# Reordered weight stream and step plan for the attention half, with earlier activation-table loads and earlier routing inside the expert turns

A Trainium2 kernel in raw Bass, reviewed for correctness before it was run.

## The reference

~~~python
import math
import jax, jax.numpy as jnp
from jax import lax
import numpy as np
D_MODEL = 1024
BATCH = 1
SEQ = 256
DEPTH = 1
HEAD_DIM = 64
N_HEADS = D_MODEL // HEAD_DIM
MOBA_HEADS = N_HEADS // 2
DIL_HEADS = N_HEADS - MOBA_HEADS
MOBA_WIDTH = MOBA_HEADS * HEAD_DIM
DIL_WIDTH = DIL_HEADS * HEAD_DIM
MIX_WIDTH = MOBA_WIDTH + DIL_WIDTH
IN_WIDTH = 3 * MIX_WIDTH
MOBA_BLOCK = 256
MOBA_TOPK = 3
MOBA_Q_CHUNK = 32
DIL_PAIRS = ((128, 1), (512, 4), (2048, 16))
DIL_BLOCK = 128
REL_BUCKETS = 32
REL_MAX_EXACT = 16
REL_MAX_DIST = 2048
PEER_HEADS = 8
PEER_N_KEYS = 128
PEER_N_EXPERTS = PEER_N_KEYS * PEER_N_KEYS
PEER_TOPK = 16
PEER_DK = 128
PEER_CHUNK = 128
DEEPNORM_ALPHA = (2 * DEPTH) ** 0.25
DEEPNORM_BETA = (8 * DEPTH) ** -0.25
LN_EPS = 1e-5
NEG_INF = -1e30
kernel_name = "hybrid_moba_dilated_peer_block"
def layer_norm(x, g, b):
    xf = x.astype(jnp.float32)
    mu = xf.mean(-1, keepdims=True)
    var = jnp.square(xf - mu).mean(-1, keepdims=True)
    return ((xf - mu) * lax.rsqrt(var + LN_EPS) * g + b).astype(x.dtype)
def rms_norm(x, g):
    xf = x.astype(jnp.float32)
    return (xf * lax.rsqrt(jnp.square(xf).mean(-1, keepdims=True) + LN_EPS) * g).astype(x.dtype)
def t5_bucket(dist):
    n = jnp.maximum(dist, 0)
    nf = jnp.maximum(n, 1).astype(jnp.float32)
    large = REL_MAX_EXACT + (jnp.log(nf / REL_MAX_EXACT) / math.log(REL_MAX_DIST / REL_MAX_EXACT)
                             * (REL_BUCKETS - REL_MAX_EXACT)).astype(jnp.int32)
    large = jnp.minimum(large, REL_BUCKETS - 1)
    return jnp.where(n < REL_MAX_EXACT, n, large)
def moba_attention(q, k, v, bias_tab):
    B, H, S, hd = q.shape
    nb = -(-S // MOBA_BLOCK)
    Sp = nb * MOBA_BLOCK
    pad = ((0, 0), (0, 0), (0, Sp - S), (0, 0))
    kp, vp = jnp.pad(k, pad), jnp.pad(v, pad)
    kblk = kp.reshape(B, H, nb, MOBA_BLOCK, hd)
    vblk = vp.reshape(B, H, nb, MOBA_BLOCK, hd)
    kmean = kblk.astype(jnp.float32).mean(3)
    qblk = jnp.arange(S) // MOBA_BLOCK
    gate = jnp.einsum('bhsd,bhnd->bhsn', q.astype(jnp.float32), kmean)
    past = jnp.arange(nb)[None, :] < qblk[:, None]
    gate = jnp.where(past, gate, -jnp.inf)
    k_sel = min(MOBA_TOPK, nb)
    _, sel = lax.top_k(gate, k_sel)
    sel_valid = jnp.arange(k_sel)[None, :] < qblk[:, None]
    scale = hd ** -0.5
    bi = jnp.arange(B)[:, None, None, None]
    hi = jnp.arange(H)[None, :, None, None]
    hi5 = jnp.arange(H)[None, :, None, None, None]
    def chunk(ci):
        t0 = ci * MOBA_Q_CHUNK
        qc = lax.dynamic_slice_in_dim(q, t0, MOBA_Q_CHUNK, 2)
        selc = lax.dynamic_slice_in_dim(sel, t0, MOBA_Q_CHUNK, 2)
        validc = lax.dynamic_slice_in_dim(sel_valid, t0, MOBA_Q_CHUNK, 0)
        qpos = t0 + jnp.arange(MOBA_Q_CHUNK)
        ks = kblk[bi, hi, selc]
        vs = vblk[bi, hi, selc]
        l_sel = jnp.einsum('bhqd,bhqkjd->bhqkj', qc, ks).astype(jnp.float32) * scale
        kpos_sel = selc[..., None] * MOBA_BLOCK + jnp.arange(MOBA_BLOCK)
        l_sel = l_sel + bias_tab[hi5, t5_bucket(qpos[:, None, None] - kpos_sel)]
        l_sel = jnp.where(validc[None, None, :, :, None], l_sel, NEG_INF)
        own0 = (t0 // MOBA_BLOCK) * MOBA_BLOCK
        ko = lax.dynamic_slice_in_dim(kp, own0, MOBA_BLOCK, 2)
        vo = lax.dynamic_slice_in_dim(vp, own0, MOBA_BLOCK, 2)
        dist = qpos[:, None] - (own0 + jnp.arange(MOBA_BLOCK))[None, :]
        l_own = jnp.einsum('bhqd,bhjd->bhqj', qc, ko).astype(jnp.float32) * scale
        l_own = jnp.where(dist >= 0, l_own + bias_tab[:, t5_bucket(dist)], NEG_INF)
        n_sel = k_sel * MOBA_BLOCK
        p = jax.nn.softmax(jnp.concatenate(
            [l_sel.reshape(B, H, MOBA_Q_CHUNK, n_sel), l_own], -1), axis=-1).astype(v.dtype)
        p_sel = p[..., :n_sel].reshape(B, H, MOBA_Q_CHUNK, k_sel, MOBA_BLOCK)
        return (jnp.einsum('bhqkj,bhqkjd->bhqd', p_sel, vs)
                + jnp.einsum('bhqj,bhjd->bhqd', p[..., n_sel:], vo))
    outs = lax.map(chunk, jnp.arange(S // MOBA_Q_CHUNK))
    return outs.transpose(1, 2, 0, 3, 4).reshape(B, H, S, hd)
def dilated_branch(q, k, v, bias_tab, window, dil):
    B, H, S, hd = q.shape
    L = S // dil
    nblk = -(-L // DIL_BLOCK)
    Lp = nblk * DIL_BLOCK
    def to_blocks(a):
        a = a.reshape(B, H, L, dil, hd).transpose(0, 1, 3, 2, 4)
        a = jnp.pad(a, ((0, 0), (0, 0), (0, 0), (0, Lp - L), (0, 0)))
        return a.reshape(B, H, dil, nblk, DIL_BLOCK, hd)
    qb, kb, vb = to_blocks(q), to_blocks(k), to_blocks(v)
    pad_prev = ((0, 0), (0, 0), (0, 0), (1, 0), (0, 0), (0, 0))
    k2 = jnp.concatenate([jnp.pad(kb, pad_prev)[:, :, :, :-1], kb], axis=4)
    v2 = jnp.concatenate([jnp.pad(vb, pad_prev)[:, :, :, :-1], vb], axis=4)
    logits = jnp.einsum('bhrnqd,bhrnkd->bhrnqk', qb, k2).astype(jnp.float32) * hd ** -0.5
    i = jnp.arange(DIL_BLOCK)[:, None]
    j = jnp.arange(2 * DIL_BLOCK)[None, :]
    off = DIL_BLOCK + i - j
    band = (off >= 0) & (off <= window // dil)
    has_prev = (jnp.arange(nblk)[:, None, None] > 0) | (j[None] >= DIL_BLOCK)
    mask = band[None] & has_prev
    bias = bias_tab[:, t5_bucket(off * dil)]
    logits = jnp.where(mask, logits + bias[:, None, None], NEG_INF)
    lse = jax.nn.logsumexp(logits, axis=-1)
    p = jnp.exp(logits - lse[..., None]).astype(v.dtype)
    o = jnp.einsum('bhrnqk,bhrnkd->bhrnqd', p, v2)
    o = o.reshape(B, H, dil, Lp, hd)[:, :, :, :L].transpose(0, 1, 3, 2, 4).reshape(B, H, S, hd)
    lse = lse.reshape(B, H, dil, Lp)[..., :L].transpose(0, 1, 3, 2).reshape(B, H, S)
    return o, lse
def dilated_attention(q, k, v, bias_tab):
    outs, lses = [], []
    for window, dil in DIL_PAIRS:
        o, l = dilated_branch(q, k, v, bias_tab, window, dil)
        outs.append(o)
        lses.append(l)
    wts = jax.nn.softmax(jnp.stack(lses, 0), axis=0)
    out = jnp.einsum('nbhs,nbhsd->bhsd', wts, jnp.stack(outs, 0).astype(jnp.float32))
    return out.astype(q.dtype)
def peer_ffn(h, w_q, sub_keys, u_tab, v_tab):
    B, S, D = h.shape
    T = B * S
    xt = h.reshape(T, D)
    q = (xt @ w_q).reshape(T, PEER_HEADS, PEER_DK)
    half = PEER_DK // 2
    s1 = jnp.einsum('thd,nd->thn', q[..., :half], sub_keys[0]).astype(jnp.float32)
    s2 = jnp.einsum('thd,nd->thn', q[..., half:], sub_keys[1]).astype(jnp.float32)
    v1, i1 = lax.top_k(s1, PEER_TOPK)
    v2, i2 = lax.top_k(s2, PEER_TOPK)
    cand = (v1[..., :, None] + v2[..., None, :]).reshape(T, PEER_HEADS, PEER_TOPK * PEER_TOPK)
    vals, pos = lax.top_k(cand, PEER_TOPK)
    e = (jnp.take_along_axis(i1, pos // PEER_TOPK, -1) * PEER_N_KEYS
         + jnp.take_along_axis(i2, pos % PEER_TOPK, -1))
    g = jax.nn.softmax(vals, axis=-1).astype(h.dtype)
    nc = T // PEER_CHUNK
    def chunk(args):
        xc, ec, gc = args
        pre = jnp.einsum('cd,chkd->chk', xc, u_tab[ec])
        a = jax.nn.gelu(pre, approximate=False) * gc
        return jnp.einsum('chk,chkd->cd', a, v_tab[ec])
    out = lax.map(chunk, (xt.reshape(nc, PEER_CHUNK, D),
                          e.reshape(nc, PEER_CHUNK, PEER_HEADS, PEER_TOPK),
                          g.reshape(nc, PEER_CHUNK, PEER_HEADS, PEER_TOPK)))
    return out.reshape(B, S, D)
def setup_inputs(seed: int = 0) -> dict:
    key = jax.random.key(seed)
    ks = jax.random.split(key, 17)
    f32 = jnp.float32
    def nrm(k, shape, s):
        return jax.random.normal(k, shape, f32) * s
    beta = DEEPNORM_BETA
    col_scale = jnp.concatenate([
        jnp.ones((2 * MOBA_WIDTH,), f32), jnp.full((MOBA_WIDTH,), beta, f32),
        jnp.ones((2 * DIL_WIDTH,), f32), jnp.full((DIL_WIDTH,), beta, f32)])
    return {
        "x": nrm(ks[0], (BATCH, SEQ, D_MODEL), 1.0),
        "c": nrm(ks[1], (BATCH, D_MODEL), 1.0),
        "w_ada": nrm(ks[2], (DEPTH, D_MODEL, 6 * D_MODEL), 0.2 * D_MODEL ** -0.5),
        "b_ada": nrm(ks[3], (DEPTH, 6 * D_MODEL), 0.01),
        "w_in": nrm(ks[4], (DEPTH, D_MODEL, IN_WIDTH), D_MODEL ** -0.5) * col_scale,
        "rel_bias": nrm(ks[5], (N_HEADS, REL_BUCKETS), 0.2),
        "gn_moba": 1.0 + nrm(ks[6], (DEPTH, MOBA_WIDTH), 0.02),
        "gn_dil": 1.0 + nrm(ks[7], (DEPTH, DIL_WIDTH), 0.02),
        "w_out": nrm(ks[8], (DEPTH, MIX_WIDTH, D_MODEL), beta * MIX_WIDTH ** -0.5),
        "ln1_g": 1.0 + nrm(ks[9], (DEPTH, D_MODEL), 0.02),
        "ln1_b": nrm(ks[10], (DEPTH, D_MODEL), 0.02),
        "w_q_peer": nrm(ks[11], (DEPTH, D_MODEL, PEER_HEADS * PEER_DK), D_MODEL ** -0.5),
        "sub_keys": nrm(ks[12], (DEPTH, 2, PEER_N_KEYS, PEER_DK // 2), (PEER_DK // 2) ** -0.5),
        "peer_u": nrm(ks[13], (DEPTH, PEER_N_EXPERTS, D_MODEL), beta * D_MODEL ** -0.5),
        "peer_v": nrm(ks[14], (DEPTH, PEER_N_EXPERTS, D_MODEL), beta),
        "ln2_g": 1.0 + nrm(ks[15], (DEPTH, D_MODEL), 0.02),
        "ln2_b": nrm(ks[16], (DEPTH, D_MODEL), 0.02),
    }
def reference(x, c, w_ada, b_ada, w_in, rel_bias, gn_moba, gn_dil, w_out, ln1_g, ln1_b,
              w_q_peer, sub_keys, peer_u, peer_v, ln2_g, ln2_b):
    B, S, D = x.shape
    bias_moba = rel_bias[:MOBA_HEADS]
    bias_dil = rel_bias[MOBA_HEADS:]
    c_act = jax.nn.silu(c)
    def heads(a, n):
        return a.reshape(B, S, n, HEAD_DIM).transpose(0, 2, 1, 3)
    for l in range(DEPTH):
        mod = c_act @ w_ada[l] + b_ada[l]
        sh1, sc1, g1, sh2, sc2, g2 = [m[:, None, :] for m in jnp.split(mod, 6, axis=-1)]
        h = x * (1 + sc1) + sh1
        proj = h @ w_in[l]
        qa, ka, va, qb, kb, vb = jnp.split(
            proj, np.cumsum([MOBA_WIDTH] * 3 + [DIL_WIDTH] * 2).tolist(), axis=-1)
        ya = moba_attention(heads(qa, MOBA_HEADS), heads(ka, MOBA_HEADS), heads(va, MOBA_HEADS), bias_moba)
        yb = dilated_attention(heads(qb, DIL_HEADS), heads(kb, DIL_HEADS), heads(vb, DIL_HEADS), bias_dil)
        ya = rms_norm(ya.transpose(0, 2, 1, 3).reshape(B, S, MOBA_WIDTH), gn_moba[l])
        yb = rms_norm(yb.transpose(0, 2, 1, 3).reshape(B, S, DIL_WIDTH), gn_dil[l])
        y = jnp.concatenate([ya, yb], axis=-1) @ w_out[l]
        x = layer_norm(DEEPNORM_ALPHA * x + (1 + g1) * y, ln1_g[l], ln1_b[l])
        h2 = x * (1 + sc2) + sh2
        f = peer_ffn(h2, w_q_peer[l], sub_keys[l], peer_u[l], peer_v[l])
        x = layer_norm(DEEPNORM_ALPHA * x + (1 + g2) * f, ln2_g[l], ln2_b[l])
    return x
_drawn_inputs = setup_inputs
def setup_inputs(seed=0):
    import zlib
    import numpy as np
    out = dict(_drawn_inputs(seed))
    spreads = {}
    factors = {'gn_moba': 11.416, 'gn_dil': 12.071, 'ln2_g': 8.351, 'ln2_b': 8.225}
    for name, (base, spread) in spreads.items():
        noise = np.random.default_rng([zlib.crc32(name.encode()), seed]).standard_normal(out[name].shape)
        drawn = base * np.exp(spread * noise) if base else spread * noise
        out[name] = __import__('jax').numpy.asarray(drawn.astype(out[name].dtype))
    for name, factor in factors.items():
        out[name] = (out[name] * factor).astype(out[name].dtype)
    return out
~~~

## The kernel before

This version passed the check below.

Parts that the change does not touch are left out, as marked.

~~~python
import math
from contextlib import ExitStack
import numpy as np
import concourse.bass as bass
from concourse import mybir
F32 = mybir.dt.float32
I32 = mybir.dt.int32
U32 = mybir.dt.uint32
ALU = mybir.AluOpType
ACT = mybir.ActivationFunctionType
AX = mybir.AxisListType
P = 128
D = 1024
T = 256
NT = T // P
KC = D // P
HD = 64
NH = 16
CH = 512
BUCKETS = 32
ROW = 384
MASKED = -1e30
ALPHA = 2.0 ** 0.25
EPS = 1e-5
SCALE = HD ** -0.5
PH = 8
NK = 128
TOPK = 16
SLOTS = PH * TOPK
PAIR = 2 * TOPK
TURNS = SLOTS // PAIR
RING = 8
WRING = 4
TAKEN = -3e38
DIAGS = 4
STREAM = [("ada", 0), ("ada", 1), ("ada", 2), ("ada", 3), ("in", 0), ("in", 1), ("ada", 4), ("in", 2), ("ada", 5),
          ("in", 3), ("ada", 6), ("ada", 7), ("in", 4), ("ada", 8), ("ada", 9), ("in", 5), ("ada", 10), ("ada", 11),
          ("out", 0), ("out", 1), ("q", 0), ("q", 1)]
G1, SH2, SC2, G2 = range(4)
UNITS = [(0, 0, 0, 0), (0, 0, 1, 0), (1, 0, 0, 0), (0, 1, 0, 0), (0, 1, 1, 0), (1, 0, 0, 1), (1, 0, 1, 0), (1, 0, 1, 1),
         (1, 1, 0, 0), (1, 1, 0, 1), (1, 1, 1, 0), (1, 1, 1, 1)]
PLAN = (
    [("bias",)] + [("wsum", c) for c in range(4)] + [("modc",), ("qk", 0, 0), ("qk", 0, 1), ("qk", 1, 0), ("qk", 1, 1)]
    + [("tflip", j) for j in range(4)]
    + [("S", 0), ("wsum", 4), ("modrow", 0), ("S", 1), ("v", 0, 0), ("Tr", 0), ("v", 0, 1), ("wsum", 5), ("modrow", 1),
       ("PV", 0), ("Tr", 1), ("S", 2), ("qk", 2, 0), ("wsum", 6), ("PV", 1), ("modrow", 2), ("Tr", 2), ("qk", 2, 1),
       ("wsum", 7), ("PV", 2), ("modrow", 3), ("qk", 3, 0), ("wsum", 8), ("modrow", 4), ("qk", 3, 1), ("wsum", 9)]
    + [("tflip", j) for j in range(4, 8)]
    + [("modrow", 5), ("S", 3), ("S", 4), ("v", 1, 0), ("Tr", 3), ("S", 5), ("v", 1, 1), ("wsum", 10), ("PV", 3), ("Tr", 4),
       ("modrow", 6), ("S", 6), ("PV", 4), ("Tr", 5), ("ny", 0), ("S", 7), ("PV", 5), ("Tr", 6), ("S", 8), ("yT", 0, 0),
       ("yT", 0, 1), ("PV", 6), ("Tr", 7), ("S", 9), ("wo", 0, 0), ("PV", 7), ("Tr", 8), ("S", 10), ("wo", 0, 1),
       ("PV", 8), ("Tr", 9), ("wsum", 11), ("ln1a", 0), ("S", 11), ("modrow", 7), ("PV", 9), ("Tr", 10), ("rows2",),
       ("ln1b", 0), ("PV", 10), ("Tr", 11), ("hT", 0, 0), ("hT", 0, 1), ("PV", 11), ("q", 0, 0), ("ny", 1),
       ("s", 0, 0, 0), ("s", 0, 0, 1), ("yT", 1, 0), ("yT", 1, 1), ("q", 0, 1), ("wo", 1, 0), ("route", 0), ("free", 0),
       ("wo", 1, 1), ("free", 1), ("ln1a", 1), ("ln1b", 1), ("q", 0, 2), ("q", 0, 3), ("s", 0, 1, 0), ("s", 0, 1, 1),
       ("hT", 1, 0), ("hT", 1, 1), ("s", 0, 2, 0), ("s", 0, 2, 1), ("s", 0, 3, 0), ("s", 0, 3, 1), ("route", 1),
       ("q", 1, 0), ("q", 1, 1), ("q", 1, 2), ("q", 1, 3)]
    + [("s", 1, i, z) for i in range(4) for z in range(2)]
)
for _m in range(8):
    PLAN.insert(PLAN.index(("modrow", _m)) + 3, ("madd", _m))
CHUNK = {key: n for n, key in enumerate(STREAM)}
STEP_BANKS = 6
NO_FILL = ("ny", "ln1a", "ln1b", "route", "rows2", "madd", "wsum", "free")
FILLS = [s for s in PLAN if s[0] not in NO_FILL]
LATE = [("wo", 1, 0), ("wo", 1, 1)]
PLACE = {s: (n % STEP_BANKS, n // STEP_BANKS) for n, s in enumerate(s for s in FILLS if s not in LATE)}
PLACE |= {s: (STEP_BANKS + n, 0) for n, s in enumerate(LATE)}
def unit_heads(u):
    t, g, par, half = UNITS[u]
    b0, n = (0, 4) if t == 0 else (2 * half, 2)
    return b0, n, 8 * g + 4 * par + b0
class Steps:
    def __init__(self, eng, sem):
        self.eng, self.sem, self.n = eng, sem, 0
    def then(self, ins):
        ins.then_inc(self.sem, 1)
        self.n = self.n + 1
    def settle(self):
        self.eng.wait_ge(self.sem, self.n)
    def settle_here(self, gate):
        self.settle()
        self.eng.sem_inc(gate, 1)
def build(nc, A, out):
    ctx = ExitStack()
    with ctx:
        def sb(name, shape, dt=F32):
            return ctx.enter_context(nc.sbuf_tensor(name, shape, dt))
        def sem(name):
            return ctx.enter_context(nc.semaphore(name))
# ... lines 91 to 95 left out
        hT_yT = sb("hT_yT", [P, KC * T])
        hT = hT_yT[:].rearrange("p (k t) -> p k t", k=KC)
        yT = hT_yT[:].rearrange("p (t k c) -> p t k c", t=NT, k=KC)
        x = sb("x", [P, NT, D])
        QT_h2T = sb("QT_h2T", [P, KC * T])
        QT = QT_h2T[:].rearrange("p (b t) -> p b t", b=KC)
        h2T = QT_h2T[:].rearrange("p (t k c) -> p t k c", t=NT, k=KC)
        KT_qT = sb("KT_qT", [P, KC * T])
        KT = KT_qT[:].rearrange("p (b t) -> p b t", b=KC)
# ... lines 105 to 107 left out
        hankel = H_s[:].rearrange("p (h k) -> p h k", h=NH)
        scores = H_s[:].rearrange("p (t h z n) -> p t h z n", t=NT, h=PH, z=2)
        T_h2 = sb("T_h2", [P, NH * T])
        toep = T_h2[:].rearrange("p (h k) -> p h k", h=NH)
        h2 = T_h2[:, 0:NT * D].rearrange("p (t c) -> p t c", t=NT)
        mod = sb("mod", [P, 4, D])
        lnw = sb("lnw", [P, 4, D])
        acc = sb("acc", [P, 4, CH])
        prob = sb("prob", [P, 2, CH])
        probT = sb("probT", [P, 2, CH])
        onehot = probT[0:BUCKETS, 0, 0:ROW]
        maskrow = probT[0:NH, 1, 0:ROW]
        biasrow = prob[0:NH, 0, 0:ROW]
        relT = sb("relT", [BUCKETS, NH])
        consts = sb("consts", [P, 2 * P + TOPK])
        ident, flip, iota = consts[:, 0:P], consts[:, P:2 * P], consts[:, 2 * P:2 * P + TOPK]
        ones = sb("ones", [P, P])
        zeros = sb("zeros", [P, P])
        cin = sb("cin", [P, KC])
        ctanh = sb("ctanh", [P, KC])
        cact = sb("cact", [P, KC])
        badac = sb("badac", [P, 2 * KC])
        modc = sb("modc", [P, 2 * KC])
        gn = sb("gn", [P, KC])
        skT = sb("skT", [P, NK])
        epsc = sb("epsc", [P, 1])
        negmax = sb("negmax", [P, len(UNITS), 4])
        psum_p = sb("psum_p", [P, len(UNITS), 4])
        prec = sb("prec", [P, len(UNITS), 4])
        ystat = sb("ystat", [P, NT, 3, 2])
        lnst = sb("lnst", [P, 2 * NT, 6])
        junk = sb("junk", [P, D], mybir.dt.bfloat16)
        diag = sb("diag", [P, DIAGS, P])
        swork = sb("swork", [P, 2, 2, NK])
        v16 = sb("v16", [P, 2, TOPK])
        i16 = sb("i16", [P, 2, TOPK], U32)
        cand = acc[:, 2, :].rearrange("p (i n) -> p i n", i=2)
        best = sb("best", [P, TOPK])
        pos = sb("pos", [P, TOPK], U32)
        pij = sb("pij", [P, 2, TOPK], U32)
        eq = acc[:, 3, :].rearrange("p (z k n) -> p z k n", z=2, k=TOPK)
        eij = sb("eij", [P, 2, TOPK])
        esum = sb("esum", [P, TOPK])
        bdiff = sb("bdiff", [P, TOPK])
        bexp = sb("bexp", [P, TOPK])
        bsum = sb("bsum", [P, 2])
        e_all = sb("e_all", [P, NT * SLOTS], I32)
        g_all = sb("g_all", [P, NT * SLOTS])
        pre = sb("pre", [P, PAIR])
        gel = sb("gel", [P, PAIR])
        idx = sb("idx", [P, 2, TOPK], I32)
        bank = [ctx.enter_context(nc.psum_tensor(f"bank{i}", [P, CH], F32))[:] for i in range(STEP_BANKS)]
        fsum = ctx.enter_context(nc.psum_tensor("fsum", [P, 2, CH], F32))
        bank += [fsum[:, 0, :], fsum[:, 1, :]]
        bank_full = [sem(f"bank_full{i}") for i in range(len(bank))]
        bank_free = [sem(f"bank_free{i}") for i in range(len(bank))]
# ... lines 164 to 195 left out
        def chunk_used(eng, key):
            m, c = key
            if m == "ada":
                eng.wait_ge(acc_ready, c + 1)
            elif m == "in":
                filled(eng, (("qk", 0, 1), ("qk", 1, 1), ("v", 0, 1), ("qk", 2, 1), ("qk", 3, 1), ("v", 1, 1))[c])
            else:
                raise ValueError("nothing follows this chunk")
        block = ctx.enter_context(nc.Block())
        @block.sync
        def _(sp):
# ... lines 207 to 211 left out
            def load(n):
                if n >= WRING:
                    chunk_used(sp, STREAM[n - WRING])
                sp.dma_start(wring[:, n % WRING], A["w"][n].rearrange("p (k n) -> p k n", k=KC)).then_inc(w_in[n % WRING], 16)
            load(0)
# ... lines 217 to 224 left out
            sp.wait_ge(biasrow_out, 16)
            shifts = bass.AP(A["scratch"].tensor, 0, [[1, P], [ROW, NH], [1, T]])
            sp.dma_start(hankel, shifts).then_inc(hankel_in, 16)
            for n in range(WRING + 2, len(STREAM)):
                load(n)
                if n == 7:
# ... lines 231 to 240 left out
            sp.wait_ge(out_done, 16 * NT)
        @block.tensor
        def _(pe):
            def open_bank(step):
# ... lines 245 to 248 left out
            def product(dst, lhs, rhs, n=KC):
                for k in range(n):
                    last = nc.tensor.matmul(dst, lhs(k), rhs(k), start=(k == 0), stop=(k == n - 1))
                return last
            for step in PLAN:
                kind = step[0]
# ... lines 255 to 257 left out
                if kind == "bias":
                    pe.wait_ge(bias_in, 48)
                    nc.tensor.matmul(dst[0:NH, 0:ROW], relT[:], onehot, start=True, stop=True).then_inc(full, 1)
                elif kind == "modc":
                    pe.wait_ge(set_ready, 1)
                    for c in range(4):
                        pe.wait_ge(acc_ready, c + 1)
                        for j in range(4):
                            last = nc.tensor.matmul(dst[:, 4 * c + j:4 * c + j + 1], acc[:, c, P * j:P * j + P],
                                                    ones[:, 0:1], start=True, stop=True)
                    last.then_inc(full, 1)
                elif kind == "qk":
                    c, i = step[1:]
                    key = ("in", (0, 1, 3, 4)[c])
                    w = chunk(pe, key)
                    pe.wait_ge(hT_ready, 1)
                    for j in range(2):
                        last = product(dst[:, T * j:T * j + T], lambda k: w[:, k, P * (2 * i + j):P * (2 * i + j) + P],
                                       lambda k: hT[:, k, :])
                    last.then_inc(full, 1)
                elif kind == "v":
                    g, t = step[1:]
                    w = chunk(pe, ("in", 2 + 3 * g))
                    product(dst[:], lambda k: hT[:, k, P * t:P * t + P], lambda k: w[:, k, :]).then_inc(full, 1)
                elif kind == "tflip":
                    pe.wait_ge(consts_in, 16)
                    pe.wait_ge(hankel_in, 16)
                    nc.tensor.matmul(dst[:], flip, H_s[:, CH * step[1]:CH * step[1] + CH], start=True, stop=True).then_inc(full, 1)
                elif kind == "modrow":
                    pe.wait_ge(set_ready, 1)
                    pe.wait_ge(acc_ready, step[1] + 5)
                    nc.tensor.matmul(dst[:], ones[:], acc[:, step[1] % 4, :], start=True, stop=True).then_inc(full, 1)
                elif kind == "S":
                    t, g, par, half = UNITS[step[1]]
                    b0, n, _ = unit_heads(step[1])
                    for i in range(2):
                        settle_bank(pe, ("qk", 2 * g, i))
                        settle_bank(pe, ("qk", 2 * g + 1, i))
                    r = slice(HD * par, HD * par + HD)
                    keys = P * (t + 1)
                    for j in range(n):
                        last = nc.tensor.matmul(dst[:, keys * j:keys * j + keys], QT[r, 4 * g + b0 + j, P * t:P * t + P],
                                                KT[r, 4 * g + b0 + j, 0:keys], start=True, stop=True)
                    last.then_inc(full, 1)
                elif kind == "Tr":
                    pe.wait_ge(exp_ready, step[1] + 1)
                    pe.wait_ge(consts_in, 16)
                    for j in range(4):
                        last = nc.tensor.transpose(dst[:, P * j:P * j + P], prob[:, step[1] % 2, P * j:P * j + P], ident)
                    last.then_inc(full, 1)
                elif kind == "PV":
                    t, g, par, half = UNITS[step[1]]
                    b0, n, _ = unit_heads(step[1])
                    settle_bank(pe, ("Tr", step[1]))
                    for tt in range(t + 1):
                        settle_bank(pe, ("v", g, tt))
                    for j in range(n):
                        c = D // 2 * g + P * (b0 + j) + HD * par
                        for kt in range(t + 1):
                            at = P * ((t + 1) * j + kt)
                            last = nc.tensor.matmul(dst[:, HD * j:HD * j + HD], probT[:, step[1] % 2, at:at + P],
                                                    V_x1[:, kt, c:c + HD], start=(kt == 0), stop=(kt == t))
                    last.then_inc(full, 1)
                elif kind == "yT":
                    t, g = step[1:]
                    pe.wait_ge(y_normed, 2 * t + 2)
                    for j in range(4):
                        last = nc.tensor.transpose(dst[:, P * j:P * j + P], y[:, t, P * (4 * g + j):P * (4 * g + j) + P], ident)
                    last.then_inc(full, 1)
                elif kind == "wo":
                    t, n = step[1:]
                    w = chunk(pe, ("out", n))
                    settle_bank(pe, ("yT", t, 0))
                    settle_bank(pe, ("yT", t, 1))
                    product(dst[:], lambda k: yT[:, t, k, :], lambda k: w[:, k, :]).then_inc(full, 1)
                elif kind == "hT":
                    t, i = step[1:]
                    pe.wait_ge(h2_ready, t + 1)
                    for j in range(4):
                        last = nc.tensor.transpose(dst[:, P * j:P * j + P], h2[:, t, P * (4 * i + j):P * (4 * i + j) + P], ident)
                    last.then_inc(full, 1)
                elif kind == "q":
                    t, i = step[1:]
                    w = chunk(pe, ("q", i // 2))
                    settle_bank(pe, ("hT", t, 0))
                    settle_bank(pe, ("hT", t, 1))
                    for j in range(2):
                        c = P * (2 * (i % 2) + j)
                        last = product(dst[:, P * j:P * j + P], lambda k: w[:, k, c:c + P], lambda k: h2T[:, t, k, :])
                    last.then_inc(full, 1)
                elif kind == "s":
                    t, i, z = step[1:]
                    pe.wait_ge(gnsk_in, 32)
                    settle_bank(pe, ("q", t, i))
                    r = slice(HD * z, HD * z + HD)
                    for j in range(2):
                        last = nc.tensor.matmul(dst[:, P * j:P * j + P], qT[r, t, 2 * i + j, :], skT[r, :], start=True, stop=True)
                    last.then_inc(full, 1)
            def slots(turn):
                for s in range(PAIR):
                    r = (s + RING // 2) % RING
                    pe.wait_ge(diag_ready, turn * PAIR + (s + 1))
                    for n in range(2):
                        last = nc.tensor.matmul(fsum[:, n, :], diag[:, s % DIAGS, :], ring[:, r, D + CH * n:D + CH * n + CH],
                                                start=False, stop=False)
                    last.then_inc(slot_free, 1)
            for step in LATE:
                settle_bank(pe, step)
            for t in range(NT):
                if t:
                    pe.wait_ge(f_taken, 2 * t)
                for n in range(2):
                    nc.tensor.matmul(fsum[:, n, :], zeros[:], prob[:, 0, :], start=True, stop=False)
                with pe.Fori(TURNS * t, TURNS * (t + 1)) as turn:
                    slots(turn)
                for n in range(2):
                    last = nc.tensor.matmul(fsum[:, n, :], zeros[:], prob[:, 0, :], start=False, stop=True)
                last.then_inc(f_ready, 1)
        @block.scalar
        def _(act):
            own = Steps(act, act_step)
            act.wait_ge(set_ready, 1)
            act.wait_ge(c_in, 32)
            nc.scalar.activation(ctanh[:], cin[:], ACT.Tanh, scale=0.5).then_inc(tanh_ready, 1)
            def route_exp(head):
                act.wait_ge(best_ready, head + 1)
                nc.scalar.activation(bexp[:], bdiff[:], ACT.Exp, accum_out=bsum[:, 0:1]).then_inc(bexp_ready, 1)
            def evacuate(step, dst, src):
                nc.scalar.copy(dst, src).then_inc(freed(step), 1)
            def deviation(i, z):
                act.wait_ge(mean_ready, i + 1)
                own.settle()
                own.then(nc.scalar.activation(junk[:], z, ACT.Square, bias=lnst[:, i, 2:3], accum_out=lnst[:, i, 3:4]))
                own.settle()
                nc.scalar.activation(lnst[:, i, 4:5], lnst[:, i, 3:4], ACT.Sqrt, bias=epsc[:], scale=1.0 / D).then_inc(std_ready, 1)
            for step in PLAN:
                kind = step[0]
                if kind == "tflip":
                    src = filled(act, step)
                    evacuate(step, T_h2[:, CH * step[1]:CH * step[1] + CH], src[:])
                elif kind == "qk":
                    c, i = step[1:]
                    dst = (QT, KT)[c % 2][:, 4 * (c // 2) + 2 * i:4 * (c // 2) + 2 * i + 2, :]
                    evacuate(step, dst, filled(act, step)[:].rearrange("p (j t) -> p j t", j=2))
                elif kind == "v":
                    g, t = step[1:]
                    evacuate(step, V_x1[:, t, CH * g:CH * g + CH], filled(act, step)[:])
                elif kind == "S":
                    t = UNITS[step[1]][0]
                    _, n, _ = unit_heads(step[1])
                    keys = P * (t + 1)
                    act.wait_ge(negmax_ready, step[1] + 1)
                    for j in range(n):
                        part = prob[:, step[1] % 2, keys * j:keys * j + keys]
                        last = nc.scalar.activation(part, part, ACT.Exp, bias=negmax[:, step[1], j:j + 1],
                                                    accum_out=psum_p[:, step[1], j:j + 1])
                    last.then_inc(exp_ready, 1)
                elif kind == "Tr":
                    if step[1] >= 2:
                        b, n = PLACE[("PV", step[1] - 2)]
                        act.wait_ge(bank_full[b], n + 1)
                    evacuate(step, probT[:, step[1] % 2, :], filled(act, step)[:])
                elif kind == "ny":
                    t = step[1]
                    for u, unit in enumerate(UNITS):
                        if unit[0] == t:
                            settle_bank(act, ("PV", u))
                    for g in range(2):
                        own.then(nc.scalar.activation(junk[:, 0:CH], y[:, t, CH * g:CH * g + CH], ACT.Square,
                                                      accum_out=ystat[:, t, 0, g:g + 1]))
                        own.settle()
                    nc.scalar.activation(ystat[:, t, 1, :], ystat[:, t, 0, :], ACT.Sqrt, bias=epsc[:],
                                         scale=1.0 / CH).then_inc(sq_ready, 1)
                elif kind == "ln1a":
                    t = step[1]
                    deviation(t, x[:, t, :])
                elif kind == "hT":
                    t, i = step[1:]
                    evacuate(step, h2T[:, t, 4 * i:4 * i + 4, :], filled(act, step)[:].rearrange("p (j c) -> p j c", j=4))
                elif kind == "q":
                    t, i = step[1:]
                    evacuate(step, qT[:, t, 2 * i:2 * i + 2, :], filled(act, step)[:, 0:2 * P].rearrange("p (j c) -> p j c", j=2))
                    if step == ("q", 1, 3):
                        act.sem_inc(slot_free, RING // 2)
                elif kind == "s":
                    t, i, z = step[1:]
                    evacuate(step, scores[:, t, 2 * i:2 * i + 2, z, :], filled(act, step)[:, 0:2 * P].rearrange("p (j n) -> p j n", j=2))
                elif kind == "route":
                    route_exp(step[1])
                elif kind == "free":
                    filled(act, ("wo", 1, step[1]))
                    act.sem_inc(slot_free, RING // 4)
            def gelus(turn, p0, p1):
                for p in range(p0, p1):
                    act.wait_ge(dots_ready, turn * (PAIR // 2) + (p + 1))
                    nc.scalar.activation(gel[:, 2 * p:2 * p + 2], pre[:, 2 * p:2 * p + 2], ACT.Gelu).then_inc(gelu_ready, 1)
            def turn_body(turn, routes):
                gelus(turn, 0, 4)
                if routes:
                    route_exp(2 * turn + 2)
                gelus(turn, 4, 12)
                if routes:
                    route_exp(2 * turn + 3)
                gelus(turn, 12, 16)
            with act.Fori(0, TURNS) as turn:
                turn_body(turn, True)
            deviation(NT, V_x1[:, 0, :])
            with act.Fori(TURNS, NT * TURNS - 1) as turn:
                turn_body(turn, True)
            turn_body(NT * TURNS - 1, False)
            deviation(NT + 1, V_x1[:, 1, :])
        @block.vector
        def _(dve):
            own = Steps(dve, dve_step)
            nc.vector.memset(ones[:], 1.0)
            nc.vector.memset(zeros[:], 0.0)
            nc.vector.memset(epsc[:], EPS).then_inc(set_ready, 1)
            def normalise(i, gate, f, res, z):
                for n in range(2):
                    src, ready, taken = f[n]
                    own.settle()
                    dve.wait_ge(*ready)
                    nc.vector.tensor_tensor(acc[:, n, :], src, gate[:, CH * n:CH * n + CH], ALU.mult).then_inc(taken[0], 1)
                    dve.wait_ge(*taken)
                    own.then(nc.vector.scalar_tensor_tensor(z[:, CH * n:CH * n + CH], res[:, CH * n:CH * n + CH], ALPHA,
                                                            acc[:, n, :], ALU.mult, ALU.add, accum_out=lnst[:, i, n:n + 1]))
                own.settle()
                nc.vector.tensor_scalar(lnst[:, i, 2:3], lnst[:, i, 0:1], lnst[:, i, 1:2], -1.0 / D,
                                        ALU.add, ALU.mult).then_inc(mean_ready, 1)
            def centre(i, z):
# ... lines 488 to 490 left out
                return nc.vector.tensor_scalar(z, z, lnst[:, i, 2:3], lnst[:, i, 5:6], ALU.add, ALU.mult)
            def route(turn, both, h):
                def settle():
                    own.settle_here(dve_gate)
# ... lines 495 to 545 left out
            for step in PLAN:
# ... lines 547 to 555 left out
                elif kind == "modc":
# ... lines 557 to 562 left out
                    for k in range(KC):
                        last = nc.vector.tensor_scalar(hT[:, k, :], xT[:, k, :], modc[:, KC + k:KC + k + 1], modc[:, k:k + 1],
                                                       ALU.mult, ALU.add)
                    last.then_inc(hT_ready, 1)
                elif kind == "wsum":
                    c = step[1]
                    w = chunk(dve, ("ada", c))
                    if c >= 4:
                        filled(dve, ("modc",) if c < 8 else ("modrow", c - 8))
                    dve.wait_ge(cact_ready, 1)
                    part = acc[:, c % 4, :]
# ... lines 574 to 580 left out
                elif kind == "madd":
                    m = step[1]
                    dve.wait_ge(rows_in, 16)
                    src = filled(dve, ("modrow", m))
                    part = mod[:, m // 2, CH * (m % 2):CH * (m % 2) + CH]
                    one = 0.0 if m // 2 == SH2 else 1.0
                    nc.vector.scalar_tensor_tensor(part, src[:], one, part, ALU.add, ALU.add).then_inc(freed(("modrow", m)), 1)
                elif kind == "S":
                    u = step[1]
                    t, g, par, half = UNITS[u]
                    b0, n, j0 = unit_heads(u)
                    keys = P * (t + 1)
                    settle_bank(dve, ("tflip", j0 // 2))
                    settle_bank(dve, ("tflip", (j0 + n - 1) // 2))
                    src = filled(dve, step)
                    if u == 0:
                        dve.wait_ge(biasrow_out, 16)
                    if u >= 2:
                        b, m = PLACE[("Tr", u - 2)]
                        dve.wait_ge(bank_full[b], m + 1)
                    view = prob[:, u % 2, :].rearrange("p (j k) -> p j k", j=n)
                    nc.vector.scalar_tensor_tensor(view, src[:].rearrange("p (j k) -> p j k", j=n), SCALE,
                                                   toep[:, j0:j0 + n, P * (1 - t):T], ALU.mult, ALU.add).then_inc(freed(step), 1)
                    settle_bank(dve, step)
                    nc.vector.tensor_reduce(negmax[:, u, 0:n], view, AX.X, ALU.max, negate=True).then_inc(negmax_ready, 1)
                elif kind == "PV":
                    u = step[1]
                    t, g, par, half = UNITS[u]
# ... lines 609 to 614 left out
                    nc.vector.tensor_tensor(dst, src[:, 0:HD * n].rearrange("p (j c) -> p j c", j=n),
                                            prec[:, u, 0:n].unsqueeze(2).broadcast_to([P, n, HD]), ALU.mult).then_inc(freed(step), 1)
                elif kind == "ny":
                    t = step[1]
                    dve.wait_ge(sq_ready, t + 1)
                    own.then(nc.vector.reciprocal(ystat[:, t, 2, :], ystat[:, t, 1, :]))
                    own.settle()
                    for g in range(2):
                        half = y[:, t, CH * g:CH * g + CH]
                        nc.vector.tensor_scalar(half, half, ystat[:, t, 2, g:g + 1], None, ALU.mult).then_inc(y_normed, 1)
                elif kind == "yT":
                    t, g = step[1:]
                    dve.wait_ge(gnsk_in, 32)
                    src = filled(dve, step)
                    nc.vector.tensor_tensor(yT[:, t, 4 * g:4 * g + 4, :], src[:].rearrange("p (j c) -> p j c", j=4),
                                            gn[:, 4 * g:4 * g + 4].unsqueeze(2).broadcast_to([P, 4, P]),
                                            ALU.mult).then_inc(freed(step), 1)
                elif kind == "ln1a":
                    t = step[1]
                    dve.wait_ge(x_in, 16)
                    f = [(bank[PLACE[("wo", t, n)][0]][:], (bank_full[PLACE[("wo", t, n)][0]], PLACE[("wo", t, n)][1] + 1),
                          (bank_free[PLACE[("wo", t, n)][0]], PLACE[("wo", t, n)][1] + 1)) for n in range(2)]
                    normalise(t, mod[:, G1, :], f, x[:, t, :], x[:, t, :])
                elif kind == "ln1b":
                    t = step[1]
                    centre(t, x[:, t, :]).then_inc(normed_ready, 1)
# ... lines 641 to 645 left out
                    if t:
                        own.then(nc.vector.tensor_tensor(V_x1[:, t, :], x[:, t, :], lnw[:, 0, :], ALU.mult))
                        own.settle()
                        own.then(nc.vector.tensor_tensor(V_x1[:, t, :], V_x1[:, t, :], lnw[:, 1, :], ALU.add))
                elif kind == "route":
                    for z in range(2):
                        settle_bank(dve, ("s", 0, 0, z))
                    before = own.n
                    route(0, scores[:, 0, step[1]], step[1])
                    route_steps = own.n - before
            dve.wait_ge(consts_in, 16)
            own.settle()
            for t in range(NT):
                for i in range(4):
                    for z in range(2):
                        settle_bank(dve, ("s", t, i, z))
            base = own.n
            def dots(turn, t, p0, p1):
                for p in range(p0, p1):
                    for s in (2 * p, 2 * p + 1):
                        r = (s + RING // 2) % RING
                        dve.wait_ge(slot_in[r], turn * (16 * PAIR // RING) + 16 * (s // RING + 1))
                        last = nc.vector.tensor_tensor_reduce(ring[:, r, 0:D], ring[:, r, 0:D], h2[:, t, :], 1.0, 0.0,
                                                              ALU.mult, ALU.add, pre[:, s:s + 1])
                    last.then_inc(dots_ready, 1)
                    dve.wait_ge(gelu_ready, turn * (PAIR // 2) + (p + 1))
                    for s in (2 * p, 2 * p + 1):
                        dve.wait_ge(slot_free, turn * PAIR + (RING + s - DIAGS + 1))
                        nc.vector.tensor_scalar(diag[:, s % DIAGS, :], ident, gel[:, s:s + 1],
                                                g_all[:, bass.ds(turn * PAIR + s, 1)], ALU.mult, ALU.mult).then_inc(diag_ready, 1)
            def turn_body(turn, t, routes):
                dots(turn, t, 0, 4)
                if routes:
                    route(turn + 1, scores_of(2 * turn + 2), 0)
                dots(turn, t, 4, 12)
                if routes:
                    route(turn + 1, scores_of(2 * turn + 3), 1)
                dots(turn, t, 12, 16)
            flat = H_s[:].rearrange("p (g z n) -> p g z n", z=2, n=NK)
            def scores_of(head):
                return flat[:, bass.ds(head, 1)].rearrange("p g z n -> p (g z) n")
            def ln2(t):
                f = [(fsum[:, n, :], (f_ready, t + 1), (f_taken, 2 * t + n + 1)) for n in range(2)]
                normalise(NT + t, mod[:, G2, :], f, V_x1[:, t, :], V_x1[:, t, :])
                own.then(centre(NT + t, V_x1[:, t, :]))
                own.settle()
                own.then(nc.vector.tensor_tensor(V_x1[:, t, :], V_x1[:, t, :], lnw[:, 2, :], ALU.mult))
                own.settle()
                nc.vector.tensor_tensor(V_x1[:, t, :], V_x1[:, t, :], lnw[:, 3, :], ALU.add).then_inc(out_ready, 1)
            with dve.Fori(0, TURNS) as turn:
                own.n = turn * (2 * route_steps) + base
                turn_body(turn, 0, True)
            own.n = base + TURNS * 2 * route_steps
            dve.wait_ge(x1_ready, 1)
            ln2(0)
            base = own.n - TURNS * 2 * route_steps
            with dve.Fori(TURNS, NT * TURNS - 1) as turn:
                own.n = turn * (2 * route_steps) + base
                turn_body(turn, 1, True)
            own.n = base + (NT * TURNS - 1) * 2 * route_steps
            turn_body(NT * TURNS - 1, 1, False)
            ln2(1)
        @block.gpsimd
        def _(pool):
            own = Steps(pool, pool_step)
            pool.wait_ge(ln_in, 16)
            for m in range(2, 6):
                settle_bank(pool, ("modrow", m))
            filled(pool, ("tflip", 7))
            own.then(nc.gpsimd.tensor_tensor(H_s[:, 0:D], lnw[:, 1, :], mod[:, SC2, :], ALU.mult))
            own.settle()
# ... lines 717 to 720 left out
            pool.wait_ge(normed_ready, 1)
            filled(pool, ("PV", len(UNITS) - 1))
            own.then(nc.gpsimd.tensor_tensor(V_x1[:, 0, :], x[:, 0, :], lnw[:, 0, :], ALU.mult))
            own.settle()
# ... lines 725 to 739 left out
def shape_constants():
# ... lines 741 to 748 left out
    maskrow = np.concatenate([np.tile(moba, (NH // 2, 1)), np.tile(dil, (NH // 2, 1))]).astype(np.float32)
    consts = np.concatenate([np.eye(P), np.eye(P)[::-1], np.tile(np.arange(TOPK), (P, 1))], 1).astype(np.float32)
    return onehot, maskrow, consts
def kernel(**inputs):
# ... lines 753 to 757 left out
    def chunks(w):
        return w.reshape(KC, P, -1, CH).transpose(2, 1, 0, 3).reshape(-1, P, KC * CH)
    w = {"ada": chunks(a["w_ada"][0]), "in": chunks(a["w_in"][0]), "out": chunks(a["w_out"][0]), "q": chunks(a["w_q_peer"][0])}
    order = [8 * g + 2 * b + par for g in range(2) for par in range(2) for b in range(4)]
    onehot, maskrow, consts = shape_constants()
    arrays = {
        "c": columns(a["c"][0]),
        "b_ada_c": columns(a["b_ada"][0, :2 * D]),
        "b_ada_r": a["b_ada"][:, 2 * D:],
        "w": np.stack([w[m][c] for m, c in STREAM]),
        "xT": a["x"][0].T.reshape(KC, P, T).transpose(1, 0, 2).reshape(P, KC * T),
        "x": a["x"][0],
# ... lines 770 to 775 left out
    }
    nc = bacc.Bacc("TRN2", target_bir_lowering=False, num_devices=1)
    feeds, A = {}, {}
    for name, v in arrays.items():
        v = np.ascontiguousarray(v)
        feeds[f"in_{name}"] = v
        A[name] = nc.dram_tensor(f"in_{name}", v.shape, mybir.dt.from_np(v.dtype), kind="ExternalInput").ap()
    A["scratch"] = nc.dram_tensor("scratch", (NH, ROW), F32, kind="Internal").ap()
    out = nc.dram_tensor("out_x", (1, T, D), F32, kind="ExternalOutput").ap()
# ... lines 785 to 788 left out
~~~

## The change

The change reorders `STREAM` and `PLAN` so that independent steps sit next to each other: two modulation sums run before the Toeplitz flips, transposes and PV products go in pairs, and `wo`, `ln1a` and `rows2` move forward among the second tile's attention units. A dummy `Sqrt` on a spare column, `load_sqrt`, pulls the table load ahead of the waits in `ny` and `deviation`. In the expert loop the two `route` calls move to pairs 2 and 8 of each turn, so that the next turn's experts are known sooner. The matmuls that close `fsum` are narrowed to one column.

~~~diff
--- before.py
+++ after.py
@@ -32,30 +32,30 @@
 RING = 8
 WRING = 4
 TAKEN = -3e38
 DIAGS = 4
-STREAM = [("ada", 0), ("ada", 1), ("ada", 2), ("ada", 3), ("in", 0), ("in", 1), ("ada", 4), ("in", 2), ("ada", 5),
-          ("in", 3), ("ada", 6), ("ada", 7), ("in", 4), ("ada", 8), ("ada", 9), ("in", 5), ("ada", 10), ("ada", 11),
+STREAM = [("ada", 0), ("ada", 1), ("ada", 2), ("ada", 3), ("in", 0), ("in", 1), ("ada", 4), ("ada", 5), ("in", 2),
+          ("ada", 6), ("in", 3), ("ada", 7), ("in", 4), ("ada", 8), ("ada", 9), ("in", 5), ("ada", 10), ("ada", 11),
           ("out", 0), ("out", 1), ("q", 0), ("q", 1)]
 G1, SH2, SC2, G2 = range(4)
 UNITS = [(0, 0, 0, 0), (0, 0, 1, 0), (1, 0, 0, 0), (0, 1, 0, 0), (0, 1, 1, 0), (1, 0, 0, 1), (1, 0, 1, 0), (1, 0, 1, 1),
          (1, 1, 0, 0), (1, 1, 0, 1), (1, 1, 1, 0), (1, 1, 1, 1)]
 PLAN = (
     [("bias",)] + [("wsum", c) for c in range(4)] + [("modc",), ("qk", 0, 0), ("qk", 0, 1), ("qk", 1, 0), ("qk", 1, 1)]
-    + [("tflip", j) for j in range(4)]
-    + [("S", 0), ("wsum", 4), ("modrow", 0), ("S", 1), ("v", 0, 0), ("Tr", 0), ("v", 0, 1), ("wsum", 5), ("modrow", 1),
-       ("PV", 0), ("Tr", 1), ("S", 2), ("qk", 2, 0), ("wsum", 6), ("PV", 1), ("modrow", 2), ("Tr", 2), ("qk", 2, 1),
-       ("wsum", 7), ("PV", 2), ("modrow", 3), ("qk", 3, 0), ("wsum", 8), ("modrow", 4), ("qk", 3, 1), ("wsum", 9)]
+    + [("wsum", 4), ("wsum", 5)] + [("tflip", j) for j in range(4)]
+    + [("modrow", 0), ("modrow", 1), ("S", 0), ("S", 1), ("v", 0, 0), ("wsum", 6), ("Tr", 0), ("Tr", 1), ("modrow", 2),
+       ("v", 0, 1), ("PV", 0), ("PV", 1), ("S", 2), ("qk", 2, 0), ("wsum", 7), ("Tr", 2), ("modrow", 3), ("qk", 2, 1),
+       ("PV", 2), ("qk", 3, 0), ("wsum", 8), ("modrow", 4), ("qk", 3, 1), ("wsum", 9)]
     + [("tflip", j) for j in range(4, 8)]
-    + [("modrow", 5), ("S", 3), ("S", 4), ("v", 1, 0), ("Tr", 3), ("S", 5), ("v", 1, 1), ("wsum", 10), ("PV", 3), ("Tr", 4),
-       ("modrow", 6), ("S", 6), ("PV", 4), ("Tr", 5), ("ny", 0), ("S", 7), ("PV", 5), ("Tr", 6), ("S", 8), ("yT", 0, 0),
-       ("yT", 0, 1), ("PV", 6), ("Tr", 7), ("S", 9), ("wo", 0, 0), ("PV", 7), ("Tr", 8), ("S", 10), ("wo", 0, 1),
-       ("PV", 8), ("Tr", 9), ("wsum", 11), ("ln1a", 0), ("S", 11), ("modrow", 7), ("PV", 9), ("Tr", 10), ("rows2",),
-       ("ln1b", 0), ("PV", 10), ("Tr", 11), ("hT", 0, 0), ("hT", 0, 1), ("PV", 11), ("q", 0, 0), ("ny", 1),
-       ("s", 0, 0, 0), ("s", 0, 0, 1), ("yT", 1, 0), ("yT", 1, 1), ("q", 0, 1), ("wo", 1, 0), ("route", 0), ("free", 0),
+    + [("modrow", 5), ("S", 3), ("S", 4), ("v", 1, 0), ("wsum", 10), ("Tr", 3), ("Tr", 4), ("S", 5), ("PV", 3), ("PV", 4),
+       ("v", 1, 1), ("modrow", 6), ("ny", 0), ("Tr", 5), ("S", 6), ("yT", 0, 0), ("yT", 0, 1), ("PV", 5), ("Tr", 6), ("S", 7),
+       ("wo", 0, 0), ("PV", 6), ("Tr", 7), ("S", 8), ("wsum", 11), ("wo", 0, 1), ("modrow", 7), ("PV", 7), ("ln1a", 0),
+       ("Tr", 8), ("S", 9), ("PV", 8), ("rows2",), ("ln1b", 0), ("Tr", 9), ("S", 10), ("PV", 9), ("hT", 0, 0), ("hT", 0, 1),
+       ("Tr", 10), ("S", 11), ("q", 0, 0), ("PV", 10), ("Tr", 11), ("s", 0, 0, 0), ("s", 0, 0, 1), ("PV", 11), ("q", 0, 1),
+       ("ny", 1), ("yT", 1, 0), ("yT", 1, 1), ("route", 0), ("wo", 1, 0), ("free", 0),
        ("wo", 1, 1), ("free", 1), ("ln1a", 1), ("ln1b", 1), ("q", 0, 2), ("q", 0, 3), ("s", 0, 1, 0), ("s", 0, 1, 1),
-       ("hT", 1, 0), ("hT", 1, 1), ("s", 0, 2, 0), ("s", 0, 2, 1), ("s", 0, 3, 0), ("s", 0, 3, 1), ("route", 1),
-       ("q", 1, 0), ("q", 1, 1), ("q", 1, 2), ("q", 1, 3)]
+       ("hT", 1, 0), ("hT", 1, 1), ("route", 1),
+       ("q", 1, 0), ("q", 1, 1), ("q", 1, 2), ("q", 1, 3), ("s", 0, 2, 0), ("s", 0, 2, 1), ("s", 0, 3, 0), ("s", 0, 3, 1)]
     + [("s", 1, i, z) for i in range(4) for z in range(2)]
 )
 for _m in range(8):
     PLAN.insert(PLAN.index(("modrow", _m)) + 3, ("madd", _m))
@@ -130,8 +130,9 @@
         modc = sb("modc", [P, 2 * KC])
         gn = sb("gn", [P, KC])
         skT = sb("skT", [P, NK])
         epsc = sb("epsc", [P, 1])
+        spare = sb("spare", [P, 1])
         negmax = sb("negmax", [P, len(UNITS), 4])
         psum_p = sb("psum_p", [P, len(UNITS), 4])
         prec = sb("prec", [P, len(UNITS), 4])
         ystat = sb("ystat", [P, NT, 3, 2])
@@ -370,9 +371,9 @@
                     nc.tensor.matmul(fsum[:, n, :], zeros[:], prob[:, 0, :], start=True, stop=False)
                 with pe.Fori(TURNS * t, TURNS * (t + 1)) as turn:
                     slots(turn)
                 for n in range(2):
-                    last = nc.tensor.matmul(fsum[:, n, :], zeros[:], prob[:, 0, :], start=False, stop=True)
+                    last = nc.tensor.matmul(fsum[:, n, 0:1], zeros[:], prob[:, 0, 0:1], start=False, stop=True)
                 last.then_inc(f_ready, 1)
         @block.scalar
         def _(act):
             own = Steps(act, act_step)
@@ -381,11 +382,15 @@
             nc.scalar.activation(ctanh[:], cin[:], ACT.Tanh, scale=0.5).then_inc(tanh_ready, 1)
             def route_exp(head):
                 act.wait_ge(best_ready, head + 1)
                 nc.scalar.activation(bexp[:], bdiff[:], ACT.Exp, accum_out=bsum[:, 0:1]).then_inc(bexp_ready, 1)
+            def load_sqrt():
+                own.settle()
+                own.then(nc.scalar.activation(spare[:], epsc[:], ACT.Sqrt))
             def evacuate(step, dst, src):
                 nc.scalar.copy(dst, src).then_inc(freed(step), 1)
             def deviation(i, z):
+                load_sqrt()
                 act.wait_ge(mean_ready, i + 1)
                 own.settle()
                 own.then(nc.scalar.activation(junk[:], z, ACT.Square, bias=lnst[:, i, 2:3], accum_out=lnst[:, i, 3:4]))
                 own.settle()
@@ -418,8 +423,9 @@
                         act.wait_ge(bank_full[b], n + 1)
                     evacuate(step, probT[:, step[1] % 2, :], filled(act, step)[:])
                 elif kind == "ny":
                     t = step[1]
+                    load_sqrt()
                     for u, unit in enumerate(UNITS):
                         if unit[0] == t:
                             settle_bank(act, ("PV", u))
                     for g in range(2):
@@ -451,15 +457,15 @@
                 for p in range(p0, p1):
                     act.wait_ge(dots_ready, turn * (PAIR // 2) + (p + 1))
                     nc.scalar.activation(gel[:, 2 * p:2 * p + 2], pre[:, 2 * p:2 * p + 2], ACT.Gelu).then_inc(gelu_ready, 1)
             def turn_body(turn, routes):
-                gelus(turn, 0, 4)
+                gelus(turn, 0, 2)
                 if routes:
                     route_exp(2 * turn + 2)
-                gelus(turn, 4, 12)
+                gelus(turn, 2, 8)
                 if routes:
                     route_exp(2 * turn + 3)
-                gelus(turn, 12, 16)
+                gelus(turn, 8, 16)
             with act.Fori(0, TURNS) as turn:
                 turn_body(turn, True)
             deviation(NT, V_x1[:, 0, :])
             with act.Fori(TURNS, NT * TURNS - 1) as turn:
@@ -673,15 +679,15 @@
                         dve.wait_ge(slot_free, turn * PAIR + (RING + s - DIAGS + 1))
                         nc.vector.tensor_scalar(diag[:, s % DIAGS, :], ident, gel[:, s:s + 1],
                                                 g_all[:, bass.ds(turn * PAIR + s, 1)], ALU.mult, ALU.mult).then_inc(diag_ready, 1)
             def turn_body(turn, t, routes):
-                dots(turn, t, 0, 4)
+                dots(turn, t, 0, 2)
                 if routes:
                     route(turn + 1, scores_of(2 * turn + 2), 0)
-                dots(turn, t, 4, 12)
+                dots(turn, t, 2, 8)
                 if routes:
                     route(turn + 1, scores_of(2 * turn + 3), 1)
-                dots(turn, t, 12, 16)
+                dots(turn, t, 8, 16)
             flat = H_s[:].rearrange("p (g z n) -> p g z n", z=2, n=NK)
             def scores_of(head):
                 return flat[:, bass.ds(head, 1)].rearrange("p g z n -> p (g z) n")
             def ln2(t):
~~~

## The check

The check is the build for the chip, then a run in the instruction-level simulator with its race detector on. The run must end, and the outputs must be finite and agree with the reference within bounds. The ways it can end:

A. it passes
B. a data race: two accesses to the same memory (SBUF, PSUM or DRAM) that nothing orders, a PSUM bank conflict among them
C. a semaphore race: a wait that different increments can meet, or an increment or clear that is not ordered with a wait and can change what the wait sees
D. deadlock or hang: instructions wait on each other for ever, whether the build finds the cycle, the simulator stops, or the run times out
E. NaN or inf turns up in an output or on the way
F. wrong values: finite, but they differ from the reference by more than the check allows
G. a read of memory that was never written or still holds another tile's data, or an access out of bounds
H. the build refuses the kernel: no space, an operand or instruction that the hardware rules do not allow, or a check of the builder such as low-precision accumulation
I. the chip stops the program with an error

## The review, before the run

PE, ACT and DVE walk the one `PLAN` in order. Fills take PSUM banks round-robin: `PLACE = {s: (n % STEP_BANKS, n // STEP_BANKS) ...}` with six banks. A new order therefore gives new bank neighbours, and those are the main risk. `open_bank` is not shown. The shown `taken` counts (`bank_free[...], n + 1`) and `settle_bank` imply that fill n of a bank waits for n frees.

**Bank reuse around `wo` and `ln1a` (least trusted).** The new text reads `("wo", 0, 0), ("PV", 6), ("Tr", 7), ("S", 8), ("wsum", 11), ("wo", 0, 1), ("modrow", 7), ("PV", 7), ("ln1a", 0)`.
- `wsum` is in `NO_FILL`. Counting fills from `wo 0 0`: PV6 +1, Tr7 +2, S8 +3, `wo 0 1` +4, modrow7 +5, PV7 +6. PV7 therefore takes the same bank as `wo 0 0`.
- In absolute numbers, `wo 0 0` is fill 52, bank 4 use 8, and PV7 is fill 58, bank 4 use 9.
- The only release of `wo 0 0` is the `tensor_tensor(acc[:, n, :], src, ...).then_inc(taken[0], 1)` in `normalise`. DVE calls it at `ln1a 0`, and it raises `bank_free[4]` from 8 to 9.
- DVE reaches PV7 before `ln1a 0`. Its PV branch reads `src[:, 0:HD * n]` from the filled bank, so it waits for `bank_full[4]` to reach 10.
- PE cannot start PV7 until `bank_free[4]` is 9. DVE will not raise it until PE has finished PV7. No other engine frees that bank, so neither moves again.
- The `madd` insertion does not help: madd7 lands after `ln1a 0`.

The old plan had a similar neighbour but survived. There the sixth fill after `wo 0 0` was Tr9, which ACT evacuates. DVE never waited on Tr9 before `ln1a 0`, so it could reach `normalise` and release PE.

**Earlier fills.** The walk up to `wo 0 0` closes. Tr1 needs madd0, modrow2 needs madd1, Tr2 needs madd2, tflip4 needs madd3, modrow5 needs madd4, S5 needs madd5 and Tr6 needs madd6. In each case DVE reaches the `madd` without needing the blocked fill.

**Weight ring.** Load n waits for chunk n-4. Load 10 needs `acc_ready` 5, load 12 needs v01, load 14 needs qk21, load 16 needs qk31, load 19 needs v11 and load 21 needs `acc_ready` 12. Each use precedes the chunk that depends on it. Safe.

**`acc` rows.** wsum 4 to 7 wait for `modc`, and wsum 8 to 11 for modrow 0 to 3. `normalise` (rows 0 and 1) and `route` (rows 2 and 3) follow the `madd`s that waited for the last readers. Safe.

**`prob` and `probT`.** S u waits for Tr u-2 full, and the evacuation of Tr u waits for PV u-2 full. Pairing Tr0/Tr1 and Tr3/Tr4 keeps both rules. Safe.

**Aliases.** `yT` overwrites `hT` after v11. The first half of `h2T` covers only group-0 `QT`, last read by S7. `qT` comes after S11. Safe.

**`load_sqrt`.** `spare` is written only by ACT after `own.settle()`, and `epsc` is covered by `set_ready`. Safe.

**Expert turns.** ACT and DVE move both route points alike, with 2 + 6 + 8 pairs on each side, so the `dots_ready`, `gelu_ready`, `best_ready` and `bexp_ready` counts still match.

**`fsum` closing.** The last matmul now covers one column with `stop=True`. It adds zero. By the Trainium skill's PSUM page the last-matmul flag has no observable effect on hardware. A simulator that tracks open groups per element might object, but only after the point above.

**Numerics.** No formula changes.

Chances: A 4%, B 1.5%, C 0.5%, D 92%, E 0.3%, F 0.7%, G 0.5%, H 0.4%, I 0.1%.

Forecast: D.

## The result

The version deadlocked.

~~~text
DeadlockException: Deadlock detected!
simulate(): machine quiescent with 6 timeline(s) still parked — deadlock:
  core 0 I-109: parked on SemWait { wait: SyncWait { sync_type: semaphore, id: 168, ant_name: Some("out_ready"), wait_mode: sem_ge_imm, wait_value: Some(1), wait_reg: None }, receive_overhead_ns: 0 }
  core 0 I-1457: parked on SemWait { wait: SyncWait { sync_type: semaphore, id: 138, ant_name: Some("mean_ready"), wait_mode: sem_ge_imm, wait_value: Some(1), wait_reg: None }, receive_overhead_ns: 4 }
  core 0 I-2152: parked on SemWait { wait: SyncWait { sync_type: semaphore, id: 104, ant_name: Some("bank_full4"), wait_mode: sem_ge_imm, wait_value: Some(10), wait_reg: None }, receive_overhead_ns: 7 }
  core 0 I-2155: parked on DeviceAcquire { device: Engine { engine: DVE, component: WAIT_STAGE }, role: OTHER, parts: DeviceParts { mask: 65535, mode: 0 } }
  core 0 I-3863: parked on SemWait { wait: SyncWait { sync_type: semaphore, id: 140, ant_name: Some("normed_ready"), wait_mode: sem_ge_imm, wait_value: Some(1), wait_reg: None }, receive_overhead_ns: 8 }
  core 0 I-607: parked on SemWait { wait: SyncWait { sync_type: semaphore, id: 112, ant_name: Some("bank_free4"), wait_mode: sem_ge_imm, wait_value: Some(9), wait_reg: None }, receive_overhead_ns: 12 }
  Core 0: DVE waits for PE, PE waits for ACT, ACT waits for DVE.
  The program has branches, so an instruction said to be still to come may never run.
  Core 0: DVE is stuck at I-2152 (TensorTensor, kernel.py:621): bank_full4 (Sem104) is 9 and must be >= 10. PE I-612 (Matmult, kernel.py:319) would add 1, but comes 5 instructions after I-607, where PE is stuck; 6 more instructions would add to it.
  Core 0: PE is stuck at I-607 (EventSemaphore, just before kernel.py:319): bank_free4 (Sem112) is 8 and must be >= 9. ACT I-1531 (TensorCopy, kernel.py:390) would add 1, but comes 46 instructions after I-1457, where ACT is stuck; 7 more instructions would add to it.
  Core 0: ACT is stuck at I-1457 (EventSemaphore, just before kernel.py:395): mean_ready (Sem138) is 0 and must be >= 1. DVE I-2165 (TensorScalarPtr, kernel.py:491) would add 1, but comes 7 instructions after I-2152, where DVE is stuck; 3 more instructions would add to it.
  Core 0: SP is stuck at I-109 (DMACopy, kernel.py:241): out_ready (Sem168) is 0 and must be >= 1. DVE I-3052 (TensorTensor, kernel.py:700) would add 1, but comes 482 instructions after I-2152, where DVE is stuck; 1 more instruction would add to it.
[cut]
~~~

## The repair

A later version passed the same check. Against the failing version:

~~~diff
--- before.py
+++ after.py
@@ -57,21 +57,21 @@
        ("q", 1, 0), ("q", 1, 1), ("q", 1, 2), ("q", 1, 3), ("s", 0, 2, 0), ("s", 0, 2, 1), ("s", 0, 3, 0), ("s", 0, 3, 1)]
     + [("s", 1, i, z) for i in range(4) for z in range(2)]
 )
 for _m in range(8):
     PLAN.insert(PLAN.index(("modrow", _m)) + 3, ("madd", _m))
 CHUNK = {key: n for n, key in enumerate(STREAM)}
 STEP_BANKS = 6
 NO_FILL = ("ny", "ln1a", "ln1b", "route", "rows2", "madd", "wsum", "free")
 FILLS = [s for s in PLAN if s[0] not in NO_FILL]
-LATE = [("wo", 1, 0), ("wo", 1, 1)]
+LATE = [("wo", t, n) for t in range(NT) for n in range(2)]
 PLACE = {s: (n % STEP_BANKS, n // STEP_BANKS) for n, s in enumerate(s for s in FILLS if s not in LATE)}
-PLACE |= {s: (STEP_BANKS + n, 0) for n, s in enumerate(LATE)}
+PLACE |= {s: (STEP_BANKS + n % 2, n // 2) for n, s in enumerate(LATE)}
 def unit_heads(u):
     t, g, par, half = UNITS[u]
     b0, n = (0, 4) if t == 0 else (2 * half, 2)
     return b0, n, 8 * g + 4 * par + b0
 class Steps:
     def __init__(self, eng, sem):
         self.eng, self.sem, self.n = eng, sem, 0
     def then(self, ins):
         ins.then_inc(self.sem, 1)
~~~

## Why

The fault is in the new order in `PLAN` together with the bank rule `PLACE = {s: (n % STEP_BANKS, n // STEP_BANKS) ...}`. The new text reads `("wo", 0, 0), ("PV", 6), ("Tr", 7), ("S", 8), ("wsum", 11), ("wo", 0, 1), ("modrow", 7), ("PV", 7), ("ln1a", 0)`.

`LATE` held only the `wo` steps of tile 1, so those of tile 0 still took part in the rotation over six banks. Counting fills from `("bias",)` as 0 and leaving out the `NO_FILL` kinds, `("wo", 0, 0)` is fill 52 and `("PV", 7)` is fill 58. Both fall in bank 4: 52 = 6·8 + 4 and 58 = 6·9 + 4.

In PE's order, `wo 0 0` comes before PV7. PE may open PV7 only once the earlier fill is freed, that is at `bank_free4` 9. In DVE's order, the PV7 branch comes before `ln1a 0`. The PV7 branch waits for `bank_full4` 10. The free of `wo 0 0` sits behind it, in `normalise`: `nc.vector.tensor_tensor(acc[:, n, :], src, gate...).then_inc(taken[0], 1)`. So DVE waits for PE's PV7, and PE waits for a DVE instruction that follows the one where DVE stands.

The tool shows these numbers: `bank_full4 (Sem104) is 9 and must be >= 10` and `bank_free4 (Sem112) is 8 and must be >= 9`.

The tool draws its cycle through ACT, because the next `bank_free4` increment it names is an ACT `TensorCopy`. By the fill count, eight frees of bank 4 were still to come, which agrees with the tool's one plus `7 more instructions`. Five are DVE's (`wo 0 0`, PV7, PV9, PV10, `yT 1 0`) and three are ACT's (`hT 1 0` and two later `s` steps). The ninth free, the one PE needs, belongs to `wo 0 0` and is DVE's.

ACT stands in `deviation`, waiting for `mean_ready`, which DVE's `ln1a 0` would raise. GpSimd's wait on `normed_ready` and SP's on `out_ready` also hang on later DVE work.

The old plan had Tr9 as the sixth fill after `wo 0 0`. By the code PE had to wait for that bank there too, but DVE waited for no blocked fill before `ln1a 0`, so it could free the bank.

The repair sets `LATE` to all four `wo` steps and places them at `(STEP_BANKS + n % 2, n // 2)`. Then `wo 0 0` and `wo 0 1` are the first uses of banks 6 and 7, and `wo 1 0` and `wo 1 1` the second. PV7 becomes fill 56, in bank 2, behind Tr6, which ACT evacuates. The second use of bank 6 or 7 waits for `ln1a 0`, and DVE reaches that without needing `wo 1`.

This removes the cycle. The existing `for step in LATE: settle_bank(pe, step)` still keeps PE from zeroing `fsum` before these banks are drained.

`load_sqrt`, the one-column closing matmul, the moved routing, the `STREAM` order and the new `PLAN` itself all remain in the passing version, so none of them is a fault that this check finds alone.

The body of `open_bank` is not printed, but PE's stuck wait shows its effect. Whether moving PV7 behind `ln1a 0` would also have served is not run.

## On a chip

The fault would hang a chip too: the waits and increments are instructions of the kernel, and each engine holds its work in the order shown. The Trainium skill's page on debugging hangs lists an unsatisfiable set of semaphore waits as a cause of kernel hangs, and says that an execute which outlives its time limit is reported as `NRT_TIMEOUT` or as status 1204; no run on a chip is shown.

## The review in hindsight

The review was right, and its deciding step was the count of fills between two steps of one bank: `wo 0 0` as fill 52 and PV7 as fill 58, "bank 4 use 8" and "bank 4 use 9". It then compared who frees the first with where that engine stands: "DVE reaches PV7 before `ln1a 0`". The tool's numbers agree with the review's: `bank_full4` 9 against 10, and `bank_free4` 8 against 9.

Its comparison with the old plan, where the sixth fill was Tr9, explains why the same bank rule had passed before.

One sentence is too broad. "No other engine frees that bank" does not hold for later uses of bank 4: ACT frees it for `hT 1 0` and for two `s` steps, and the tool draws its cycle through such an ACT increment. The claim that holds is the one stated two bullets earlier, that the free of `wo 0 0` itself comes only from `normalise`.

## What to carry to other kernels

When steps that take banks in rotation are reordered, recompute the bank and use number of every fill, and for each reuse find the engine and the instruction that frees the earlier fill. If that engine, in its own order, first waits for the later fill, the two wait on each other for ever. Look first at fills that are freed long after they are made, such as one drained by a later step. Giving those fills banks outside the rotation, as the repair does, takes them out of that count; the uses of their own banks, and cycles that run through other engines, still have to be checked in the same way.
